# Two-layer modulated network with spatial gating, retention, pooling and feed-forward

A Trainium2 kernel in Tile, and a series of changes to it. Each change is traced through the code, then its result is given.

The kernel keeps the residual stream as eight [128, 512] tiles `self.x` and runs two layers over them, as a list of steps that each consume streamed weight units. Operands are split into high and low parts, and TensorE sums three products per pair into PSUM banks: 6 slots of tag `ps` and 2 of tag `us`. VectorE and ScalarE drain the banks, apply norms, gates and activations, and write the next operands into tag `b4`, a pool of 31 SBUF slots. Weights and parked intermediates move by DMAs on the sync queue. The framework derives the semaphore waits that the data needs from the recorded reads and writes of each tile, and a tile waits for a slot of its tag before its first write.

## The inputs

The reference program's inputs, by name, type and shape:

~~~text
x: float32 [1, 512, 1024]
c: float32 [1, 1024]
positions: int32 [1, 512]
w_ada: float32 [2, 1024, 6144]
b_ada: float32 [2, 6144]
norm1: float32 [2, 1024]
norm2: float32 [2, 1024]
w_in: float32 [2, 1024, 9216]
ws_gmlp: float32 [2, 4, 128, 128]
bs_gmlp: float32 [2, 4, 128]
vnorm_gmlp: float32 [2, 1024]
w_pool: float32 [2, 4, 256, 256]
b_pool: float32 [2, 4, 256]
pool_scale: float32 [2, 1024]
w_branch: float32 [2, 3, 1024, 1024]
w_out: float32 [2, 1024, 1024]
w_ff1: float32 [2, 1024, 4096]
w_ff2: float32 [2, 4096, 1024]
final_norm: float32 [1024]
~~~

## The kernel

This version passes the check below. Parts that the changes do not touch are left out, as marked.

~~~python
import math
from contextlib import ExitStack
import numpy as np
import concourse.bass as bass
import concourse.bacc as bacc
import concourse.tile as tile
from concourse import mybir
from concourse.bass_utils import run_bass_kernel_spmd
F32 = mybir.dt.float32
F32R = mybir.dt.float32r
I32 = mybir.dt.int32
AF = mybir.ActivationFunctionType
ALU = mybir.AluOpType
P = 128
D = 1024
S = 512
KB = D // P
DEPTH = 2
H = 4
NCH = S // P
EPS = 1e-6
WINDOWS = (2, 4, 8, 16)
PAD = 16
DFF = 4096
OFF_Q, OFF_K, OFF_V, OFF_G = 0, 512, 1024, 2048
OFF_U, OFF_VS, OFF_P, OFF_GATE = 3072, 4096, 5120, 6144
SH1, SC1, GT1, SH2, SC2, GT2 = range(6)
V_BADA = 0
V_N1 = V_BADA + DEPTH * 48
V_N2 = V_N1 + DEPTH * KB
V_FN = V_N2 + DEPTH * KB
V_VN = V_FN + KB
V_BP = V_VN + DEPTH * KB
V_PS = V_BP + DEPTH * KB
V_END = V_PS + DEPTH * KB
C_INVF = 0
C_SIGN = 1
C_RC = 2
C_END = C_RC + 4 * PAD
LOOKAHEAD = 2
UNIT_BUFS = 4
MIX_BEHIND = 3
BIG_BUFS = 31
HT = S // 2
FORMS = {"W1a": (0, 0), "W1b": (0, S), "S1": (1, 0), "S2": (1, S), "S3": (2, 0), "S4": (2, S), "W2b": (3, 0)}
ORDERED = {kb: "mid" for kb in range(2, KB - 2)} | {KB - 2: "last", KB - 1: None}
HALVES = (slice(0, S // 2), slice(S // 2, S))
def two_pi_parts(n):
    from decimal import Decimal, getcontext
    getcontext().prec = 60
    rest = Decimal("6.28318530717958647692528676655900576839433879875021164")
    parts = []
    for _ in range(n):
        e = math.floor(math.log2(abs(float(rest)))) - 11
        q = int((rest / (Decimal(2) ** e)).to_integral_value())
        part = Decimal(q) * (Decimal(2) ** e)
        parts.append(float(part))
# ... lines 58 to 75 left out
class Split:
    def __init__(self, pool, name):
        self.pool, self.name = pool, name
        self.t = {}
    def part(self, which, kb):
        key = (which, kb // 2)
        if key not in self.t:
            self.t[key] = self.pool.tile([P, 2, S], F32R, tag="b4", name=f"{self.name}_{which}{kb // 2}")
        return self.t[key][:, kb % 2, :]
    def hi(self, kb):
        return self.part("hi", kb)
    def lo(self, kb):
        return self.part("lo", kb)
    def two(self, which, k2):
        self.part(which, 2 * k2)
        return self.t[which, k2]
class Weights:
    def __init__(self, hi, lo):
        self.t = hi, lo
    def part(self, i, o, n):
        return self.t[i][:, o:o + n]
    def hi(self, o, n=P):
        return self.part(0, o, n)
    def lo(self, o, n=P):
        return self.part(1, o, n)
class Halved:
    def __init__(self, b, act):
        self.b, self.act = b, act
        self.sums = {}
    def add(self, p, f=None):
        b = self.b
        if f is None:
            f = []
            for k2 in (p, p + KB // 4):
                f.append(b.b4("f32"))
                hi, lo = (self.act.two(w, k2).bitcast(F32) for w in ("hi", "lo"))
                b.ttn(f[-1], hi, lo, ALU.add)
        upper, lower = f
        r11, r12, r21, r22 = upper[:, :, :HT], upper[:, :, HT:], lower[:, :, :HT], lower[:, :, HT:]
        raws = [b.b4("tsum").rearrange("p a (k s) -> p a k s", k=2) for _ in range(2)]
        t1, t2, t3, t4 = (raws[i // 2][:, i % 2] for i in range(4))
        b.ttn(t1, r12, r11, ALU.subtract)
        b.ttn(t2, r22, t1, ALU.subtract)
        b.ttn(t3, r22, r12, ALU.subtract)
        b.ttn(t4, r21, t2, ALU.subtract)
        for names, raw in zip((("T1", "T2"), ("T3", "T4")), raws):
            hi, lo = (b.big.tile([P, 2, 2, HT], F32R, tag="b4", name=b.name("tpart")) for _ in range(2))
            b.act(hi, raw, AF.Copy)
            b.ttn(lo, raw, hi.bitcast(F32), ALU.subtract)
            for i, n in enumerate(names):
                self.sums[n, p] = [t[:, i] for t in (hi, lo)]
# ... lines 127 to 132 left out
class Builder:
    def __init__(self, tc, ctx, ins, out, wstream, order):
# ... lines 135 to 139 left out
        self.const = ctx.enter_context(tc.tile_pool(name="const", bufs=1))
        self.big = ctx.enter_context(tc.tile_pool(name="big", bufs=BIG_BUFS))
        self.wraw = ctx.enter_context(tc.tile_pool(name="wraw", bufs=4))
        self.whl = ctx.enter_context(tc.tile_pool(name="whl", bufs=UNIT_BUFS))
        self.sums = ctx.enter_context(tc.tile_pool(name="sums", bufs=1))
        self.dram = ctx.enter_context(tc.tile_pool(name="dram", bufs=1, space=bass.MemoryType.DRAM))
        self.tmp = ctx.enter_context(tc.tile_pool(name="tmp", bufs=8))
        self.psum = ctx.enter_context(tc.tile_pool(name="psum", bufs=6, space=bass.MemoryType.PSUM))
        self.seeded = ctx.enter_context(tc.tile_pool(name="seeded", bufs=2, space=bass.MemoryType.PSUM))
        self.n_t = 0
    def in_order(self):
        e = mybir.EngineType
        return self.tc.manual_schedule(engines={e.PE, e.DVE, e.Activation})
    def name(self, s):
        self.n_t += 1
        return f"{s}_{self.n_t}"
    def tt(self, s="t", dt=F32):
        return self.tmp.tile([P, PAD + S], dt, tag="t", name=self.name(s))[:, :S]
    def padded(self, s):
        return self.tmp.tile([P, PAD + S], F32, tag="t", name=self.name(s))
    def bank(self):
        return self.psum.tile([P, S], F32, tag="ps", name=self.name("ps"))
    def ubank(self):
        return self.seeded.tile([P, S], F32, tag="us", name=self.name("us"))
    def b4(self, s):
        return self.big.tile([P, 2, S], F32, tag="b4", name=self.name(s))
    def stt(self, out, in0, sc, op0, in1, op1):
        self.nc.vector.scalar_tensor_tensor(out, in0, sc, in1, op0, op1)
    def ttn(self, out, a, b, op):
        self.nc.vector.tensor_tensor(out, a, b, op)
    def act(self, out, in_, f, **k):
        self.nc.scalar.activation(out, in_, f, **k)
    def split(self, sp, kb, src):
        self.act(sp.hi(kb), src, AF.Copy)
        self.ttn(sp.lo(kb), src, sp.hi(kb).bitcast(F32), ALU.subtract)
    def load_raw(self, key, early=False):
# ... lines 176 to 179 left out
        else:
            raw = self.wraw.tile([P, D], F32, tag="raw", name=self.name("raw"))
        self.nc.sync.dma_start(out=raw, in_=self.wstream[i])
        return raw
    def unit(self):
        return tuple(self.whl.tile([P, D], F32R, tag="w" + w, name=self.name("w" + w)) for w in ("hi", "lo"))
# ... lines 186 to 207 left out
    def load_pair(self, keys):
# ... lines 209 to 211 left out
        def make(group):
            if group == 0:
                return self.split_unit(r1)
            if group == 1:
                s = self.sums.tile([P, D], F32, tag="sum", name=self.name("sum"))
# ... lines 217 to 225 left out
        return make
    def vec(self, base, l, kb):
        c = base + l * KB + kb
        return self.vecs[:, c:c + 1]
# ... lines 230 to 242 left out
    def modv(self, l, m, kb):
        return self.mod[l][:, m * KB + kb:m * KB + kb + 1]
    def step(self, keys, fn, mods=0, ordered=None):
        self.steps.append((list(keys), fn, mods, ordered))
    def step_pending(self, keys, following):
        k, make = self.pending
        self.step(k + list(keys), make(following), ordered="first")
    def run(self, mod_queue):
# ... lines 251 to 320 left out
        load_until(len(pieces))
    def mm3(self, ps, whi, wlo, ahi, alo, start, stop, weights_stationary=True, loose=False):
        mm = self.nc.tensor.matmul
        pairs = ((whi, ahi), (whi, alo), (wlo, ahi)) if weights_stationary else \
# ... lines 325 to 328 left out
    def a_unit(self, w, act, kbs=range(KB), c0=0, width=P, ps=None, koff=0, tok=slice(0, S)):
        ps = self.bank() if ps is None else ps
        kbs = list(kbs)
        for i, kb in enumerate(kbs):
            o = (koff + i) * width + c0
            self.mm3(ps[:, tok], w.hi(o), w.lo(o), act.hi(kb)[:, tok], act.lo(kb)[:, tok],
                     i == 0, i == len(kbs) - 1)
        return ps
# ... lines 337 to 361 left out
    def setup(self):
        nc, const, ins = self.nc, self.const, self.ins
        self.x = []
        cin = self.b4("cin").rearrange("p a s -> p (a s)")[:1, :]
        nc.sync.dma_start(out=cin, in_=ins["c"])
        self.vecs = const.tile([P, V_END], F32, name="vecs")
        nc.sync.dma_start(out=self.vecs, in_=ins["vecs"])
        self.cc = const.tile([P, C_END], F32, name="cc")
        self.ones_d = const.tile([P, P], F32, name="ones_d")
        nc.vector.memset(self.ones_d, 1.0 / D)
        self.one_row = const.tile([1, P], F32, name="one_row")
        nc.vector.memset(self.one_row, 1.0)
        self.eps8 = self.b4("eps8")[:, 0, :]
        nc.vector.memset(self.eps8, KB * EPS)
        self.ones_h = const.tile([P, P], F32, name="ones_h")
        nc.vector.memset(self.ones_h, 1.0 / 256)
        self.cos = const.tile([P, S], F32, name="cos")
        self.sin = const.tile([P, S], F32, name="sin")
        self.acc = [const.tile([P, 48], F32, name=f"acc{l}") for l in range(DEPTH)]
        self.mod = [const.tile([P, 48], F32, name=f"mod{l}") for l in range(DEPTH)]
        self.cact = const.tile([P, D], F32, name="cact")
        for i in range(2):
            ps, th = self.bank(), self.tt("th")
            nc.tensor.matmul(ps, lhsT=self.one_row, rhs=cin[:, i * S:(i + 1) * S], start=True, stop=True)
            self.act(th, ps, AF.Tanh, scale=0.5)
            self.stt(self.cact[:, i * S:(i + 1) * S], th, 1.0, ALU.add, ps, ALU.mult)
    def load_x(self):
        nc = self.nc
        nc.scalar.preload_act_table(AF.Abs_reciprocal_sqrt)
        self.ms0 = ms = self.bank()
        self.rstd = self.b4("rstd")[:, 0, :]
        warm = self.bank()
        nc.tensor.matmul(warm, lhsT=self.ones_d, rhs=self.eps8, start=True, stop=True)
        nc.tensor.matmul(ms, lhsT=self.ones_d, rhs=self.eps8, start=True, stop=False)
        for kb in range(KB):
            t = self.const.tile([P, S], F32, name=f"x{kb}")
            nc.sync.dma_start(out=t, in_=self.ins["xT"][kb * P:(kb + 1) * P, :])
            self.x.append(t)
            sq = self.tt("sq")
            self.act(sq, t, AF.Square)
            if kb % 2 == 0:
                first = sq
                continue
            self.ttn(sq, first, sq, ALU.add)
            nc.tensor.matmul(ms, lhsT=self.ones_d, rhs=sq, start=False, stop=kb == KB - 1)
        for _ in range(4):
            nc.tensor.matmul(warm, lhsT=self.ones_d, rhs=self.eps8, start=True, stop=True)
    def late_consts(self):
        nc, ins = self.nc, self.ins
        self.tc.keep_in_program_order(nc.sync.dma_start(out=self.cc, in_=ins["consts"]))
        self.posi = self.tmp.tile([P, PAD + S], I32, tag="t", name="posi")[:, :S]
        self.tc.keep_in_program_order(nc.sync.dma_start(out=self.posi, in_=ins["positions"].partition_broadcast(P)))
    def rotary_tables(self):
        nc = self.nc
        C = two_pi_parts(5)
        MAGIC = 1.5 * 2.0 ** 23
        v = nc.vector
        r, n1, n2, n3 = self.tt("rot"), self.tt("rot"), self.tt("rot"), self.tt("rot")
        v.tensor_copy(r, self.posi)
        v.tensor_scalar(r, r, self.cc[:, C_INVF:C_INVF + 1], None, ALU.mult)
        def rnd(n, s):
            v.tensor_scalar(n, r, 1.0 / (2 * math.pi * s), MAGIC, ALU.mult, ALU.add)
            v.tensor_scalar(n, n, MAGIC, float(s), ALU.subtract, ALU.mult)
        def sub(n, c):
            self.stt(r, n, -c, ALU.mult, r, ALU.add)
        rnd(n1, 2.0 ** 22)
        sub(n1, C[0]); sub(n1, C[1])
# ... lines 429 to 435 left out
        v.tensor_scalar(r, r, 3.1415925, -3.1415925, ALU.min, ALU.max)
        self.stt(n1, r, -1.0, ALU.mult, r, ALU.max)
        v.tensor_scalar(n1, n1, -1.0, math.pi / 2, ALU.mult, ALU.add)
        v.tensor_scalar(n2, r, self.cc[:, C_SIGN:C_SIGN + 1], None, ALU.mult)
        self.act(self.cos, n1, AF.Sin)
        self.act(self.sin, n2, AF.Sin)
    def rsqrt(self, ms, out):
        n = ms.shape[-1]
        y, q = self.tt("rs")[:, :n], self.tt("rq")[:, :n]
        self.act(y, ms, AF.Abs_reciprocal_sqrt)
        self.ttn(q, ms, y, ALU.mult)
        self.stt(q, q, -0.5, ALU.mult, y, ALU.mult)
        self.stt(out, q, 1.5, ALU.add, y, ALU.mult)
    def norm_begin(self):
        self.ntot = None
        self.rstd = self.b4("rstd")[:, 0, :]
        self.tc.keep_in_program_order(self.nc.scalar.preload_act_table(AF.Abs_reciprocal_sqrt))
    def norm_add(self, kb, tok=slice(0, S)):
        sq = self.tt("sq")[:, tok]
        self.act(sq, self.x[kb][:, tok], AF.Square)
        if kb == 0:
            self.ntot = self.b4("ntot")[:, 0, :]
            self.nsq0 = sq
        elif kb == 1:
            self.stt(self.ntot, self.nsq0, KB * EPS, ALU.add, sq, ALU.add)
        elif kb < KB - 1:
            self.ttn(self.ntot[:, tok], self.ntot[:, tok], sq, ALU.add)
        else:
            return sq
    def norm_block(self, h, l, sc, sh, kbs, tok=slice(0, S), between=None, keep=None):
        ts = [self.tt("nt")[:, tok] for _ in kbs]
        for kb, t in zip(kbs, ts):
            self.norm_high(h, l, sc, sh, kb, tok, t)
            if keep is not None:
                self.act(keep(kb)[:, tok], t, AF.Identity, bias=self.modv(l, sh, kb))
        for i, (kb, t) in enumerate(zip(kbs, ts)):
            if between is not None and i == len(ts) - 1:
                between()
            self.norm_low(h, l, sh, kb, tok, t)
    def norm_high(self, h, l, sc, sh, kb, tok, t):
        self.stt(t, self.x[kb][:, tok], self.modv(l, sc, kb), ALU.mult, self.rstd[:, tok], ALU.mult)
        self.act(h.hi(kb)[:, tok], t, AF.Identity, bias=self.modv(l, sh, kb))
    def norm_low(self, h, l, sh, kb, tok, t):
        self.stt(h.lo(kb)[:, tok], t, self.modv(l, sh, kb), ALU.add, h.hi(kb)[:, tok].bitcast(F32), ALU.subtract)
    def layer(self, l):
# ... lines 481 to 489 left out
        def win(col):
            return ("A", "w_in", l, None, 0, col)
        def v_mm1(w, kb, t, n):
            self.mm3(st["vps"][2 * t + n], w.hi(n * S, S), w.lo(n * S, S),
                     h.hi(kb)[:, t * P:(t + 1) * P], h.lo(kb)[:, t * P:(t + 1) * P],
                     kb == 0, kb == KB - 1, weights_stationary=False)
        def v_mm(w, kb, ts):
            for t in ts:
                for n in range(2):
                    v_mm1(w, kb, t, n)
        def v_last():
            st["v"] = self.dram.tile([NCH, P, D], F32, tag="v", name=self.name("v"))
            for t in range(NCH):
                vt = self.b4("v")
                for n in range(2):
                    self.act(vt[:, n, :], st["vps"][2 * t + n], AF.Copy)
                nc.sync.dma_start(out=st["v"][t], in_=vt.rearrange("p a s -> p (a s)"))
        def v_startup(kb):
            def f(w, mod1=None, mod2=None, wnext=None, tail=None):
                if kb == 0:
                    st["vps"] = [self.ubank() if i < 2 else self.bank() for i in range(2 * NCH)]
                    h0, h1 = HALVES
                    ms, rs = self.ms0, self.rstd
                    t = self.tt("nt")[:, h0]
                    def ready():
                        self.rsqrt(ms[:, h0], rs[:, h0])
                        self.norm_high(h, l, SC1, SH1, 0, h0, t)
                    w, low = w(ready)
                    low()
                    self.norm_low(h, l, SH1, 0, h0, t)
                    self.rsqrt(ms[:, h1], rs[:, h1])
                    self.norm_block(h, l, SC1, SH1, (0,), h1, mod1)
                    banks = [(t, n) for t in range(NCH) for n in range(2)]
                    for half in (banks[:4], banks[4:]):
                        for i in range(3):
                            for t, n in half:
                                a = (h.hi if i < 2 else h.lo)(0)[:, t * P:(t + 1) * P]
                                nc.tensor.matmul(st["vps"][2 * t + n], lhsT=a,
                                                 rhs=w.part(1 if i == 1 else 0, n * S, S),
                                                 start=i == 0, stop=False)
                    mod2()
                    return wnext(lambda: None)
                else:
                    t = self.tt("nt")
                    self.norm_high(h, l, SC1, SH1, kb, slice(0, S), t)
                    w, low = w
                    low()
                    if mod1 is not None:
                        mod1()
                    self.norm_low(h, l, SH1, kb, slice(0, S), t)
                got = None
                if mod2 is not None:
                    mod2()
                    got = wnext(lambda: None)
                if tail is not None:
                    tail()
                v_mm(w, kb, range(NCH))
                if kb == KB - 1:
                    v_last()
                return got
            return f
        def v_following(i, units, between=None):
            if i == 0:
                st["vps"] = [None] * (2 * NCH)
            elif i == 2:
                return self.norm_block(h, l, SC1, SH1, (2,))
            self.norm_block(h, l, SC1, SH1, (0, 1), HALVES[i], between)
            def group(kb, t, n):
                def f():
                    if kb == 0:
                        st["vps"][2 * t + n] = self.ubank() if t == 0 else self.bank()
                    v_mm1(units[kb], kb, t, n)
                return f
            return [group(kb, t, n) for kb in range(2) for t in (2 * i, 2 * i + 1) for n in range(2)]
        def v_step(kb):
            def f(w):
                if kb < KB - 1:
                    self.norm_block(h, l, SC1, SH1, (kb + 1,))
                v_mm(w, kb, range(NCH))
                if kb == KB - 1:
                    v_last()
            return f
        def vkey(kb):
            return ("K", "w_in", l, None, kb, OFF_V)
        if l == 0:
            for kb in range(KB):
                self.step([vkey(kb)], v_startup(kb))
        else:
            self.step_pending([vkey(0), vkey(1)], v_following)
            for kb in range(2, KB):
                self.step([vkey(kb)], v_step(kb), ordered=ORDERED[kb])
        def vs_step(n, k2):
            def f(w):
                if k2 == 0:
                    st["gps"] = [self.bank() for _ in range(NCH)]
                    if n == 0:
                        st["vg"] = [self.b4("vg") for _ in range(NCH)]
                        if l == 0:
                            self.late_consts()
                            self.rotary_tables()
                        pin = self.tc.keep_in_program_order
                        mix = self.b4("mix")
                        self.wsT, self.bbc = (mix[:, i, :].rearrange("p (h s) -> p h s", h=H) for i in range(2))
                        pin(nc.sync.dma_start(out=self.wsT, in_=self.ins["wsT"][l]))
                        pin(nc.sync.dma_start(out=self.bbc, in_=self.ins["bs"][l:l + 1].partition_broadcast(P)))
                        nc.gpsimd.affine_select(self.wsT, self.wsT, pattern=[[0, H], [1, P]], base=0,
                                                channel_multiplier=-1, compare_op=ALU.is_ge, fill=0.0)
                if n == 1 and k2 in (0, 2):
                    hx.add(k2 // 2)
                for t in range(NCH):
                    for i in range(2):
                        kb = 2 * k2 + i
                        self.mm3(st["gps"][t], w.hi(i * S, S), w.lo(i * S, S),
                                 h.hi(kb)[:, t * P:(t + 1) * P], h.lo(kb)[:, t * P:(t + 1) * P],
                                 kb == 0, kb == KB - 1, weights_stationary=False)
                if k2 == 3:
                    for t in range(NCH):
                        self.act(st["vg"][t][:, n, :], st["gps"][t], AF.Gelu_apprx_tanh)
                    self.vs_stats(n, st)
            return f
        for n in range(2):
            for k2 in range(4):
                self.step([("K2", "w_in", l, None, k2, OFF_VS + n * S)], vs_step(n, k2), mods=0)
        def qk_step(hd, what):
            def f(w):
                if what == "q":
                    if hd % 2 == 0:
                        self.dec = self.b4("dec")
                        nc.sync.dma_start(out=self.dec, in_=self.ins["decay"][:, hd:hd + 2, :])
                    vh = self.b4("vh").rearrange("p a (b e) -> p (a b) e", b=2)
                    nc.sync.dma_start(out=vh, in_=st["v"][:, :, hd * 256:(hd + 1) * 256].rearrange("t p e -> p t e"))
                    st["v", hd] = vh
                ps = self.a_unit(w, h)
                r, m = self.tt("qk" + what), self.tt("m")
                self.ttn(r, ps, self.cos, ALU.mult)
                self.ttn(m[:64], ps[64:], self.sin[64:], ALU.mult)
                self.ttn(m[64:], ps[:64], self.sin[:64], ALU.mult)
                self.ttn(r, r, m, ALU.add)
                st[what] = r
            return f
        def g_step(hd, e):
            def f(w):
                ps = self.a_unit(w, h)
                if e == 0:
                    st["sg", hd] = self.b4("sg")
                t = self.tt("tg")
                self.act(t, ps, AF.Tanh, scale=0.5)
                self.stt(st["sg", hd][:, e, :], t, 1.0, ALU.add, ps, ALU.mult)
            return f
        def scores(hd):
            q, k = st.pop("q"), st.pop("k")
            sc = []
            for j in range(NCH):
                ps = self.bank()
                w = S - j * P
                nc.tensor.matmul(ps[:, :w], lhsT=k[:, j * P:(j + 1) * P], rhs=q[:, j * P:], start=True, stop=True)
                if j == 0:
                    t = self.b4("sc")
                    a = t[:, 0, :]
                elif j == 1:
                    a = t[:, 1, :w]
                elif j == 2:
                    t = self.b4("sc")
                    a = t[:, 0, :w]
                else:
# ... lines 655 to 658 left out
        def attend(hd):
            sc = st.pop(("sc", hd))
            ops = []
            sq = []
# ... lines 663 to 689 left out
                def kf(w, hd=hd):
                    if hd > 0:
                        attend(hd - 1)
                    qk_step(hd, "k")(w)
                self.step([win(OFF_K + hd * P)], kf)
                def g0(w, hd=hd):
                    if hd > 0:
                        attend_norm(hd - 1)
                    g_step(hd, 0)(w)
                self.step([win(OFF_G + hd * 256)], g0)
                def gf(w, hd=hd):
                    g_step(hd, 1)(w)
                    scores(hd)
                self.step([win(OFF_G + hd * 256 + P)], gf)
        hx = Halved(self, h)
        parked = self.dram.tile([2, KB // 2, P, D], F32, tag="merged", name=self.name("parked"))
        def recall(n, k2):
            merged[k2] = self.b4("merged")
            nc.sync.dma_start(out=merged[k2].rearrange("p a s -> p (a s)"), in_=parked[n, k2])
        def gate_step(n, k2):
            def f(form):
                hooks = {}
                if n == 0 and k2 == 1:
                    attend(H - 1)
                    hooks["W1b"] = lambda: attend_norm(H - 1)
                g = self.b4("gate")
                def tanh(out, in_):
                    self.act(out, in_, AF.Tanh, scale=0.5)
                self.pair(form, hx, g, tanh, hooks)
                tanh(g[:, :, HT:], g[:, :, HT:])
                for i in range(2):
                    st["gate", 2 * k2 + i] = g[:, i, :]
                if (n, k2) in ((0, 1), (2, 0)):
                    recall(0 if n == 2 else 1, 0)
            return f
        def branch_step(n, y, c):
            def f(w):
                k2, i = c // 2, c % 2
                if n == 1 and i == 0:
                    merged[k2] = self.b4("merged")
                if n != 1 and i == 0 and k2 + 1 < KB // 2:
                    recall(0 if n == 2 else 1, k2 + 1)
                ps = self.a_unit(w, y)
                t = st.pop(("gate", c))
                m = merged[k2][:, i, :]
                if n == 1:
                    self.stt(m, t, 1.0, ALU.add, ps, ALU.mult)
                else:
                    self.stt(t, t, 1.0, ALU.add, ps, ALU.mult)
                    self.ttn(m, m, t, ALU.add)
                if n == 2:
                    self.split(mrg, c, m)
                elif i == 1:
                    nc.sync.dma_start(out=parked[n, k2], in_=merged[k2].rearrange("p a s -> p (a s)"))
            return f
        def gates(n, k2, mods=0):
            c = OFF_GATE + n * D + 2 * k2 * P
            self.step([("pair", win(c), win(c + P))], gate_step(n, k2), mods=mods)
        def branch(n, y, mods=0):
            ahead = 2 if n == 0 else 1
            for k2 in range(ahead):
                gates(n, k2, mods)
            for k2 in range(KB // 2):
                for c in (2 * k2, 2 * k2 + 1):
                    self.step([("A", "w_branch", l, n, 0, c * P)], branch_step(n, y, c), mods=mods)
                if k2 + ahead < KB // 2:
                    gates(n, k2 + ahead, mods)
        def u_step(c):
            def f(w):
                ps = self.a_unit(w, h)
                st["gu", c] = gu = self.tt("gu")
                self.act(gu, ps, AF.Gelu_apprx_tanh)
                for e in range(KB) if c == KB - 1 else ():
                    if e >= c - MIX_BEHIND:
                        mix_step(e)
                if c < KB - 1 and c >= MIX_BEHIND:
                    mix_step(c - MIX_BEHIND)
            return f
        def mix_step(c):
            g = c // 2
            mx = self.bank()
            for t in range(NCH):
                nc.tensor.matmul(mx[:, t * P:(t + 1) * P],
                                 lhsT=st["vg"][t][:, c // 4, (c % 4) * P:(c % 4) * P + P],
                                 rhs=st["wsr"][t // 2][:, t % 2, g * P:(g + 1) * P], start=True, stop=True)
            y = self.tt("ysg")
            bb = self.bbc[:, g, :].unsqueeze(1).to_broadcast([P, NCH, P])
            self.stt(y.rearrange("p (a s) -> p a s", a=NCH), mx.rearrange("p (a s) -> p a s", a=NCH),
                     self.vec(V_VN, l, c), ALU.mult, bb, ALU.add)
            self.ttn(y, y, st.pop(("gu", c)), ALU.mult)
            self.split(ysgu, c, y)
        for c in range(KB):
            self.step([win(OFF_U + c * P)], u_step(c), mods=1)
        branch(1, ysgu, mods=1)
        retention()
        branch(0, yret, mods=1 if l == 0 else 0)
        def p_step(c):
            def f(w):
                ps = self.a_unit(w, h)
                g = c // 2
                wd = WINDOWS[g]
                pt, w0, w1 = (self.padded("pool") for _ in range(3))
                pwork = (w0, w1)
                nc.gpsimd.memset(pt[:, :PAD], 0.0)
                self.act(pt[:, PAD:], ps, AF.Copy)
                src, n, i = pt, 1, 0
                while n < wd:
                    dst = pwork[i % 2]
                    self.ttn(dst[:, n:], src[:, n:], src[:, :PAD + S - n], ALU.add)
                    if n * 2 < wd:
                        nc.vector.memset(dst[:, :n], 0.0)
                    src, n, i = dst, n * 2, i + 1
                o = pwork[i % 2][:, PAD:]
                self.stt(o, src[:, PAD:], 1.0 / wd, ALU.mult, pt[:, PAD:], ALU.subtract)
                rc = self.cc[:, C_RC + g * PAD:C_RC + (g + 1) * PAD]
                f16 = self.tt("f16")[:, :PAD]
                self.ttn(f16, src[:, PAD:2 * PAD], rc, ALU.mult)
                self.ttn(o[:, :PAD], f16, pt[:, PAD:2 * PAD], ALU.subtract)
                self.split(pooled, c, o)
            return f
        def wpool_step(c0):
            def f(w):
                for gg in range(2):
                    g = c0 // 2 + gg
                    for e in range(2):
                        c = 2 * g + e
                        ps = self.a_unit(w, pooled, kbs=(2 * g, 2 * g + 1), c0=e * P, width=256, koff=2 * gg)
                        t = self.tt("yp")
                        nc.vector.tensor_scalar(t, ps, self.vec(V_BP, l, c), self.vec(V_PS, l, c), ALU.add, ALU.mult)
                        self.split(ypool, c, t)
            return f
        for c in range(KB):
# ... lines 822 to 831 left out
        def residual(g, c, ps, tok=slice(0, S)):
            self.stt(self.x[c][:, tok], ps[:, tok], self.modv(l, g, c), ALU.mult, self.x[c][:, tok], ALU.add)
        def res_step(act, g, c, last):
            def f(w):
                if last and c == 0:
                    self.norm_begin()
                ps = self.a_unit(w, act)
                residual(g, c, ps)
                if last:
                    self.norm_add(c)
            return f
        def res_last(act, g, following):
            def f(w6, w7, *units):
                h0, h1 = HALVES
                a, b = KB - 2, KB - 1
                ms = [None, None]
                def unit(w, tok, kbs=range(KB), ps=None):
                    ps = self.bank() if ps is None else ps
                    for kb in kbs:
                        o = kb * P
                        self.mm3(ps[:, tok], w.hi(o), w.lo(o), act.hi(kb)[:, tok],
                                 act.lo(kb)[:, tok], kb == 0, kb == KB - 1)
                    return ps
                def stat(i, rhs, start):
                    if start:
                        ms[i] = self.bank()
                    tok = HALVES[i]
                    nc.tensor.matmul(ms[i][:, tok], lhsT=self.ones_d, rhs=rhs, start=start, stop=not start)
                p6 = unit(w6, h0)
                residual(g, a, p6, h0)
                self.norm_add(a, h0)
                p7 = unit(w7, h0)
                residual(g, b, p7, h0)
                sq = self.norm_add(b, h0)
                p6 = unit(w6, h1, range(0, 6))
                stat(0, self.ntot[:, h0], True)
                stat(0, sq, False)
                self.rsqrt(ms[0][:, h0], self.rstd[:, h0])
                unit(w6, h1, range(6, KB), p6)
                p7 = unit(w7, h1)
                def last_blocks():
                    nonlocal sq
                    residual(g, a, p6, h1)
                    sq6 = self.tt("sq")[:, h1]
                    self.act(sq6, self.x[a][:, h1], AF.Square)
                    residual(g, b, p7, h1)
                    sq = self.norm_add(b, h1)
                    self.ttn(self.ntot[:, h1], self.ntot[:, h1], sq6, ALU.add)
                groups = following(0, units, last_blocks)
                cut = 5 * len(groups) // 16 + (2 if units == () else 1)
                for emit in groups[:cut]:
                    emit()
                stat(1, self.ntot[:, h1], True)
                stat(1, sq, False)
                self.rsqrt(ms[1][:, h1], self.rstd[:, h1])
                for emit in groups[cut:]:
                    emit()
                for emit in following(1, units):
                    emit()
                if following.__name__ != "final":
                    following(2, units)
            return f
        def res_steps(keys, act, g, last):
            n = KB - 2 if last else KB
            for c in range(n):
                self.step([keys[c]], res_step(act, g, c, last), mods=0 if last else 1)
            if last:
                self.pending = (keys[n:], lambda following: res_last(act, g, following))
        res_steps([("A", "w_out", l, None, 0, c * P) for c in range(KB)], mrg, GT1, True)
        h2 = Split(self.big, f"hh{l}")
        h2x = Halved(self, h2)
        hid = [Split(self.big, f"hid{l}_{q}") for q in range(4)]
        whole = {}
        def keep(kb):
            if kb // 2 not in whole:
                whole[kb // 2] = self.b4("h32")
            return whole[kb // 2][:, kb % 2, :]
        def norm2(kbs, *a):
            self.norm_block(h2, l, SC2, SH2, kbs, *a, keep=keep)
        def act2(q, c, ps):
            r, s = self.tt("r"), self.tt("s")
            self.act(r, ps, AF.Relu)
            self.act(s, r, AF.Square)
            self.split(hid[q], c, s)
        def ff1_mm(w, kb, c, tok=slice(0, S)):
            self.mm3(st["fps"][c][:, tok], w.hi(c * P), w.lo(c * P),
                     h2.hi(kb)[:, tok], h2.lo(kb)[:, tok], kb == 0 and tok.start == 0, kb == KB - 1)
        def ff1_following(i, units, between=None):
            if i == 0:
                st["fps"] = [None] * KB
            elif i == 2:
                return norm2((2,))
            norm2((0, 1), HALVES[i], between)
            def group(kb, c):
                def f():
                    if kb == 0 and i == 0:
                        st["fps"][c] = self.ubank() if c < 2 else self.bank()
                    ff1_mm(units[kb], kb, c, HALVES[i])
                return f
            order = [(kb, c) for kb in range(2) for c in range(KB - 1)] + [(0, KB - 1), (1, KB - 1)]
            return [group(kb, c) for kb, c in order]
        def ff1_kb(kb):
            def f(w):
                if kb < KB - 1:
                    norm2((kb + 1,))
                for p in range(2):
                    if kb == 5 + p:
                        h2x.add(p, (whole.pop(p), whole.pop(p + 2)))
                cs = [*range(2, KB), 0, 1]
                for c in cs:
                    ff1_mm(w, kb, c)
                if kb == KB - 1:
                    for c in cs:
                        act2(0, c, st["fps"][c])
            return f
        def ff1_step(q, c):
            def f(w):
                act2(q, c, self.a_unit(w, h2))
            return f
        def wff1(q, c):
            return ("A", "w_ff1", l, None, 0, q * D + c * P)
        def ff1_pair(q, k2):
            def f(form):
                y = self.b4("pair")
                relu = lambda out, in_: self.act(out, in_, AF.Relu)
                self.pair(form, h2x, y, relu)
                relu(y[:, :, HT:], y[:, :, HT:])
                self.act(y, y, AF.Square)
                hi, lo = (hid[q].two(w, k2) for w in ("hi", "lo"))
                self.act(hi, y, AF.Copy)
                self.ttn(lo, y, hi.bitcast(F32), ALU.subtract)
            return f
        def ff1(q, k2s):
            for k2 in k2s:
                if q == 1 and k2 < 2:
                    for c in (2 * k2, 2 * k2 + 1):
                        self.step([wff1(q, c)], ff1_step(q, c))
                else:
                    self.step([("pair", wff1(q, 2 * k2), wff1(q, 2 * k2 + 1))], ff1_pair(q, k2))
        def ff2(q):
            res_steps([("A", "w_ff2", l, None, q * D, c * P) for c in range(KB)], hid[q], GT2, q == 3)
        def fkey(kb):
            return ("K", "w_ff1", l, None, kb, 0)
        self.step_pending([fkey(0), fkey(1)], ff1_following)
        for kb in range(2, KB):
            self.step([fkey(kb)], ff1_kb(kb), ordered=ORDERED[kb])
        ff1(1, (0, 1))
        ff2(0)
        ff1(1, (2, 3))
        ff1(2, (0,))
        ff2(1)
        ff1(2, (1, 2, 3))
        ff1(3, (0,))
        ff2(2)
        ff1(3, (1, 2, 3))
        ff2(3)
    def vs_stats(self, n, st):
        nc = self.nc
        if n == 0:
            st["vss"] = self.const.tile([P, 5 * NCH], F32, name=self.name("vss"))
        ss = st["vss"]
        ms, y, q, s0 = (ss[:, i * NCH:(i + 1) * NCH] for i in range(1, 5))
        junk = self.b4("junk")[:, 0, :]
        for t in range(NCH):
            a = st["vg"][t][:, n, :]
            acc = (s0 if n == 0 else ss)[:, t:t + 1]
            nc.vector.tensor_tensor_reduce(out=junk, in0=a, in1=a, scale=1.0, scalar=0.0, op0=ALU.mult, op1=ALU.add,
                                           accum_out=acc)
        if n == 0:
            return
        self.ttn(ss[:, :NCH], ss[:, :NCH], s0, ALU.add)
        nc.vector.tensor_scalar(ms, ss[:, :NCH], 1.0 / D, EPS, ALU.mult, ALU.add)
        self.act(y, ms, AF.Abs_reciprocal_sqrt)
        self.ttn(q, ms, y, ALU.mult)
        self.stt(q, q, -0.5, ALU.mult, y, ALU.mult)
        self.stt(y, q, 1.5, ALU.add, y, ALU.mult)
        st["wsr"] = [self.b4("wsr") for _ in range(2)]
        for t in range(NCH):
            nc.vector.tensor_scalar(st["wsr"][t // 2][:, t % 2, :], self.wsT.rearrange("p h s -> p (h s)"),
                                    y[:, t:t + 1], None, ALU.mult)
    def final(self, i, units, between=None):
        nc = self.nc
        tok = HALVES[i]
        def pair(k2):
            def f():
                t = self.b4("fo")[:, :, tok]
                for j in range(2):
                    kb = 2 * k2 + j
                    self.stt(t[:, j, :], self.x[kb][:, tok], self.vecs[:, V_FN + kb:V_FN + kb + 1], ALU.mult,
                             self.rstd[:, tok], ALU.mult)
                o = self.out[k2 * 2 * P:(k2 + 1) * 2 * P, tok].rearrange("(a p) s -> p a s", p=P)
                nc.sync.dma_start(out=o, in_=t)
            return f
        pair(0)()
# ... lines 1026 to 1028 left out
    def build(self):
# ... lines 1030 to 1039 left out
        for m in mods[:2]:
            self.load_unit(m, early=True)()
        for kb in range(1, KB):
            k, f, *rest_ = self.steps[kb]
            self.steps[kb] = ([mods[2 * kb], mods[2 * kb + 1]] + k, f, *rest_)
        self.run(rest)
def n_units():
    per = 9216 // P + 3 * KB + 2 + KB + 2 * (DFF // P) + 48
    return DEPTH * per
# ... lines 1049 to 1067 left out
def cols(v):
    return np.ascontiguousarray(v).reshape(-1, P).T
SHAPES = {
# ... lines 1071 to 1074 left out
def build_program():
    nc = bacc.Bacc("TRN2", target_bir_lowering=False, num_devices=1, dynamic_dma_scratch_size=1024)
    ins = {k: nc.dram_tensor(f"in_{k}", s, dt, kind="ExternalInput").ap() for k, (s, dt) in SHAPES.items()}
    wstream = nc.dram_tensor("in_weights", (n_units(), P, D), F32, kind="ExternalInput").ap()
    out = nc.dram_tensor("out_0_dram", (D, S), F32, kind="ExternalOutput").ap()
# ... lines 1080 to 1099 left out
def kernel(**inputs):
    a = {k: np.asarray(v) for k, v in inputs.items()}
    nc, order = build_program()
    r = run_bass_kernel_spmd(nc, [pack(a, order)], core_ids=[0])
    return np.ascontiguousarray(r.results[0]["out_0_dram"].T)[None]
~~~

## The check

Each version is built for the chip and then run in the instruction-level simulator with its race detector on. The run must end, and the outputs must be finite and agree with the reference within bounds. A version can fail by a data race (a PSUM bank conflict among them), a semaphore race, a deadlock, NaN or inf, wrong values, a read of memory that it has not written, or a refusal by the build. The simulator fills memory that was never written with NaN and refuses most reads of bytes that still belong to an earlier tile. Tile gives a tile its slot at its first write; tiles of one tag take their slots in the order in which the code first writes them, while other ready work may be reordered; a deadlock over slots is found when the kernel is built.

## Change 1, to the kernel above

~~~diff
--- before.py
+++ after.py
@@ -925,7 +925,7 @@
             def group(kb, c):
                 def f():
                     if kb == 0 and i == 0:
-                        st["fps"][c] = self.ubank() if c < 2 else self.bank()
+                        st["fps"][c] = self.ubank() if c >= KB - 2 else self.bank()
                     ff1_mm(units[kb], kb, c, HALVES[i])
                 return f
             order = [(kb, c) for kb in range(2) for c in range(KB - 1)] + [(0, KB - 1), (1, KB - 1)]
~~~

The change gives the two `ubank()` slots of the first feed-forward step to columns 6 and 7 of `st["fps"]`, and `bank()` slots to columns 0 to 5. Two things are to be checked: whether both `us` slots are free when columns 6 and 7 are first written, and whether `stat(1, ...)` can obtain a `ps` bank for `ms[1]` after the first `cut` groups hold theirs.

The printed takers of tag `us` before this step in layer 0 are `st["vps"][0]` and `st["vps"][1]`, which `v_last` copies out with `AF.Copy`. In `order`, counted from 0, column 6 stands at position 6 and column 7 at position 14. `cut` is 5 * 16 // 16 + 1 = 6, so both lie in `groups[cut:]`, and the `us` slots play no part before `stat(1, ...)`.

The first six groups are (0, 0) to (0, 5), and each now calls `self.bank()`. Tag `ps` has 6 slots. `p6`, `p7` and `ms[0]` have been read by `residual` and `rsqrt` and return theirs, so the six columns take all 6. Then `ms[i] = self.bank()` for i = 1 asks for a seventh.

A column's bank is released by the Relu of `act2` in the last `ff1_kb` step. That column first needs matmuls on `h2` in `HALVES[1]`, whose `norm_high` reads `self.rstd[:, h1]`. Only `self.rsqrt(ms[1][:, h1], self.rstd[:, h1])` writes those values, and `ms[1]` is waiting for a column's bank. The circle is closed, so the build finds a deadlock.

Verdict: it deadlocks.

Result: the version deadlocked.

~~~text
DeadlockException: Deadlock detected!
Tile raw_885_5607 (needed by I-5608, InstDMACopy from kernel.py::182) is waiting for a slot of tag 'raw' of pool 'wraw' (bufs=4); all of that tag's slots are held by raw_869_5493, raw_872_5499, raw_876_5534, raw_881_5572.
Tile ps_860_5386 (needed by I-5387, InstMatmult from kernel.py::859) is waiting for a slot of tag 'ps' of pool 'psum' (bufs=6); all of that tag's slots are held by ps_854_5362, ps_855_5366, ps_856_5370, ps_857_5374, ps_858_5378, ps_859_5382.
If the tiles on a line above must be live at the same time, raise bufs= for their tag or give some of them another tag.
  line 1102, in kernel: nc, order = build_program()
  line 1081, in build_program: with tile.TileContext(nc, schedule_with_timeline_sim=True) as tc:
~~~

## Change 2, to the kernel above

~~~diff
--- before.py
+++ after.py
@@ -985,21 +985,15 @@
         ff2(2)
         ff1(3, (1, 2, 3))
         ff2(3)
-    def vs_stats(self, n, st):
+    def vs_stats(self, l, st):
         nc = self.nc
-        if n == 0:
-            st["vss"] = self.const.tile([P, 5 * NCH], F32, name=self.name("vss"))
-        ss = st["vss"]
-        ms, y, q, s0 = (ss[:, i * NCH:(i + 1) * NCH] for i in range(1, 5))
-        junk = self.b4("junk")[:, 0, :]
+        ss = self.const.tile([P, 4 * NCH], F32, name=self.name("vss"))
+        ms, y, q = ss[:, NCH:2 * NCH], ss[:, 2 * NCH:3 * NCH], ss[:, 3 * NCH:]
+        junk = self.b4("junk").rearrange("p a s -> p (a s)")
         for t in range(NCH):
-            a = st["vg"][t][:, n, :]
-            acc = (s0 if n == 0 else ss)[:, t:t + 1]
+            a = st["vg"][t].rearrange("p a s -> p (a s)")
             nc.vector.tensor_tensor_reduce(out=junk, in0=a, in1=a, scale=1.0, scalar=0.0, op0=ALU.mult, op1=ALU.add,
-                                           accum_out=acc)
-        if n == 0:
-            return
-        self.ttn(ss[:, :NCH], ss[:, :NCH], s0, ALU.add)
+                                           accum_out=ss[:, t:t + 1])
         nc.vector.tensor_scalar(ms, ss[:, :NCH], 1.0 / D, EPS, ALU.mult, ALU.add)
         self.act(y, ms, AF.Abs_reciprocal_sqrt)
         self.ttn(q, ms, y, ALU.mult)
~~~

The change rewrites `vs_stats` to reduce both halves of each `st["vg"][t]` in one pass and to take `l` as first parameter; its call in `vs_step` stays the same. Two things are to be checked: whether both halves of `st["vg"][t]` are written before every call of `vs_stats` reads them, and whether the four column groups of the smaller `vss` tile stay disjoint.

`vs_step` writes `st["vg"][t][:, n, :]` for one n when `k2 == 3`, and then calls `self.vs_stats(n, st)`. At n = 0 each of the four tiles has columns 0 to 511 written; columns 512 to 1023 get their Gelu four steps later, at n = 1. The early return `if n == 0:` is gone, and `a` is now all 1024 columns. `vg` comes from tag `b4`, whose slots pass from tile to tile, and taking a slot writes nothing. The first `tensor_tensor_reduce` of the n = 0 call therefore reads 512 columns that are still an earlier tile's bytes, and the simulator refuses that read.

The 16 columns of `ss` are disjoint: sums in 0 to 3, `ms` in 4 to 7, `y` in 8 to 11, `q` in 12 to 15. The body never uses `l`, so receiving `n` there changes nothing.

What breaks is the simulator's rule on foreign bytes. On a chip the n = 1 call would replace `st["wsr"]` with tiles computed from a fresh `ss` before `mix_step` reads it.

Verdict: it reads memory that it has not written, or goes out of bounds.

Result: the version read memory that it had not written, or went out of bounds.

~~~text
RuntimeError: Attempt to read data for sbuf tensor vg_99_581 (id: 113) accessed memory that's potentially conflicting with
  - raw_45_250 (line 165, 
~~~

## Change 3, to the kernel above

~~~diff
--- before.py
+++ after.py
@@ -39,7 +39,6 @@
 C_END = C_RC + 4 * PAD
 LOOKAHEAD = 2
 UNIT_BUFS = 4
-MIX_BEHIND = 3
 BIG_BUFS = 31
 HT = S // 2
 FORMS = {"W1a": (0, 0), "W1b": (0, S), "S1": (1, 0), "S2": (1, S), "S3": (2, 0), "S4": (2, S), "W2b": (3, 0)}
@@ -605,7 +604,8 @@
                 if k2 == 3:
                     for t in range(NCH):
                         self.act(st["vg"][t][:, n, :], st["gps"][t], AF.Gelu_apprx_tanh)
-                    self.vs_stats(n, st)
+                    if n == 1:
+                        self.vs_stats(l, st)
             return f
         for n in range(2):
             for k2 in range(4):
@@ -757,27 +757,21 @@
         def u_step(c):
             def f(w):
                 ps = self.a_unit(w, h)
-                st["gu", c] = gu = self.tt("gu")
+                gu = self.tt("gu")
                 self.act(gu, ps, AF.Gelu_apprx_tanh)
-                for e in range(KB) if c == KB - 1 else ():
-                    if e >= c - MIX_BEHIND:
-                        mix_step(e)
-                if c < KB - 1 and c >= MIX_BEHIND:
-                    mix_step(c - MIX_BEHIND)
-            return f
-        def mix_step(c):
-            g = c // 2
-            mx = self.bank()
-            for t in range(NCH):
-                nc.tensor.matmul(mx[:, t * P:(t + 1) * P],
-                                 lhsT=st["vg"][t][:, c // 4, (c % 4) * P:(c % 4) * P + P],
-                                 rhs=st["wsr"][t // 2][:, t % 2, g * P:(g + 1) * P], start=True, stop=True)
-            y = self.tt("ysg")
-            bb = self.bbc[:, g, :].unsqueeze(1).to_broadcast([P, NCH, P])
-            self.stt(y.rearrange("p (a s) -> p a s", a=NCH), mx.rearrange("p (a s) -> p a s", a=NCH),
-                     self.vec(V_VN, l, c), ALU.mult, bb, ALU.add)
-            self.ttn(y, y, st.pop(("gu", c)), ALU.mult)
-            self.split(ysgu, c, y)
+                g = c // 2
+                mx = self.bank()
+                for t in range(NCH):
+                    nc.tensor.matmul(mx[:, t * P:(t + 1) * P],
+                                     lhsT=st["vg"][t][:, c // 4, (c % 4) * P:(c % 4) * P + P],
+                                     rhs=st["wsr"][t // 2][:, t % 2, g * P:(g + 1) * P], start=True, stop=True)
+                y = self.tt("ysg")
+                bb = self.bbc[:, g, :].unsqueeze(1).to_broadcast([P, NCH, P])
+                self.stt(y.rearrange("p (a s) -> p a s", a=NCH), mx.rearrange("p (a s) -> p a s", a=NCH),
+                         self.vec(V_VN, l, c), ALU.mult, bb, ALU.add)
+                self.ttn(y, y, gu, ALU.mult)
+                self.split(ysgu, c, y)
+            return f
         for c in range(KB):
             self.step([win(OFF_U + c * P)], u_step(c), mods=1)
         branch(1, ysgu, mods=1)
@@ -937,11 +931,10 @@
                 for p in range(2):
                     if kb == 5 + p:
                         h2x.add(p, (whole.pop(p), whole.pop(p + 2)))
-                cs = [*range(2, KB), 0, 1]
-                for c in cs:
+                for c in range(KB):
                     ff1_mm(w, kb, c)
                 if kb == KB - 1:
-                    for c in cs:
+                    for c in range(KB):
                         act2(0, c, st["fps"][c])
             return f
         def ff1_step(q, c):
@@ -985,21 +978,15 @@
         ff2(2)
         ff1(3, (1, 2, 3))
         ff2(3)
-    def vs_stats(self, n, st):
+    def vs_stats(self, l, st):
         nc = self.nc
-        if n == 0:
-            st["vss"] = self.const.tile([P, 5 * NCH], F32, name=self.name("vss"))
-        ss = st["vss"]
-        ms, y, q, s0 = (ss[:, i * NCH:(i + 1) * NCH] for i in range(1, 5))
-        junk = self.b4("junk")[:, 0, :]
+        ss = self.const.tile([P, 4 * NCH], F32, name=self.name("vss"))
+        ms, y, q = ss[:, NCH:2 * NCH], ss[:, 2 * NCH:3 * NCH], ss[:, 3 * NCH:]
+        junk = self.b4("junk").rearrange("p a s -> p (a s)")
         for t in range(NCH):
-            a = st["vg"][t][:, n, :]
-            acc = (s0 if n == 0 else ss)[:, t:t + 1]
+            a = st["vg"][t].rearrange("p a s -> p (a s)")
             nc.vector.tensor_tensor_reduce(out=junk, in0=a, in1=a, scale=1.0, scalar=0.0, op0=ALU.mult, op1=ALU.add,
-                                           accum_out=acc)
-        if n == 0:
-            return
-        self.ttn(ss[:, :NCH], ss[:, :NCH], s0, ALU.add)
+                                           accum_out=ss[:, t:t + 1])
         nc.vector.tensor_scalar(ms, ss[:, :NCH], 1.0 / D, EPS, ALU.mult, ALU.add)
         self.act(y, ms, AF.Abs_reciprocal_sqrt)
         self.ttn(q, ms, y, ALU.mult)
~~~

The change makes `vs_stats` one full-width pass called only at `n == 1`, moves the mixing into `u_step`, and walks the `st["fps"]` columns in plain order. Two things are to be checked: whether every `st["vg"]` half and `wsr` tile is written before its readers, and whether the new order of `act2` frees PSUM banks in time for the tiles that follow.

`vs_step` writes `[:, 0, :]` of the four `vg` tiles at n = 0, k2 = 3 and `[:, 1, :]` at n = 1, k2 = 3. `vs_stats` is called only after the second, so its 1024-column reduction reads two written halves of 512. Four `tensor_scalar` calls then fill `st["wsr"][t // 2][:, t % 2, :]`, two tiles of two halves. The `u_step` steps are appended after the eight `vs_step` steps, and their indices `c // 4`, `t % 2` and `(g + 1) * P` up to 512 stay inside what is written. `gu` is written by the Gelu of the step that multiplies by it, and the two banks `ps` and `mx` are both read within that step.

`ff1_following` gives all eight columns their slots, 2 of `us` and 6 of `ps`, and `ff1_kb` takes none. At kb = 7 `act2` now drains columns 0 and 1 first; the Relu on column 2 frees the first `ps` slot for the `a_unit` of `ff1_step(1, 0)`. That Relu needs earlier matmuls and a `tmp` tile, but no new bank. The eight `hid[0]` tiles precede later `b4` tiles in either order, so no wait turns back on itself.

Verdict: it passes the check.

Result: the version passed the check.

## Change 4, to the kernel above

~~~diff
--- before.py
+++ after.py
@@ -605,7 +605,8 @@
                 if k2 == 3:
                     for t in range(NCH):
                         self.act(st["vg"][t][:, n, :], st["gps"][t], AF.Gelu_apprx_tanh)
-                    self.vs_stats(n, st)
+                    if n == 1:
+                        self.vs_stats(l, st)
             return f
         for n in range(2):
             for k2 in range(4):
@@ -985,21 +986,15 @@
         ff2(2)
         ff1(3, (1, 2, 3))
         ff2(3)
-    def vs_stats(self, n, st):
+    def vs_stats(self, l, st):
         nc = self.nc
-        if n == 0:
-            st["vss"] = self.const.tile([P, 5 * NCH], F32, name=self.name("vss"))
-        ss = st["vss"]
-        ms, y, q, s0 = (ss[:, i * NCH:(i + 1) * NCH] for i in range(1, 5))
-        junk = self.b4("junk")[:, 0, :]
+        ss = self.const.tile([P, 4 * NCH], F32, name=self.name("vss"))
+        ms, y, q = ss[:, NCH:2 * NCH], ss[:, 2 * NCH:3 * NCH], ss[:, 3 * NCH:]
+        junk = self.b4("junk").rearrange("p a s -> p (a s)")
         for t in range(NCH):
-            a = st["vg"][t][:, n, :]
-            acc = (s0 if n == 0 else ss)[:, t:t + 1]
+            a = st["vg"][t].rearrange("p a s -> p (a s)")
             nc.vector.tensor_tensor_reduce(out=junk, in0=a, in1=a, scale=1.0, scalar=0.0, op0=ALU.mult, op1=ALU.add,
-                                           accum_out=acc)
-        if n == 0:
-            return
-        self.ttn(ss[:, :NCH], ss[:, :NCH], s0, ALU.add)
+                                           accum_out=ss[:, t:t + 1])
         nc.vector.tensor_scalar(ms, ss[:, :NCH], 1.0 / D, EPS, ALU.mult, ALU.add)
         self.act(y, ms, AF.Abs_reciprocal_sqrt)
         self.ttn(q, ms, y, ALU.mult)
~~~

The change calls `vs_stats` only after the second half of `vg`, where one reduction over the whole row replaces two half-row reductions and their sum. Two things are to be checked: whether both halves of each `st["vg"][t]` are written when that single call reads them, and whether `ss[:, :NCH]` holds the full sum, apart from `ms`, `y` and `q`.

`self.act(st["vg"][t][:, n, :], st["gps"][t], AF.Gelu_apprx_tanh)` runs for four values of t at n = 0, k2 = 3 and again at n = 1, k2 = 3. The call of `vs_stats` stands below the second of these loops, under `if n == 1:`. Each tile then has 2 * 512 = 1024 written columns, exactly those that `a` covers. The framework has both activations in the tile's access history, so the VectorE reduction waits for them.

`ss` has 4 * 4 = 16 columns. The four reductions put one sum of 1024 squares each into columns 0 to 3. `ms` takes 4 to 7, `y` 8 to 11 and `q` 12 to 15, so no group overlaps another. The scale `1.0 / D` has D = 1024, which matches the width of the sum, and the partial sum `s0` disappears together with its addition. `junk` spans a whole `b4` tile of 1024 columns, as wide as `in0`.

`y` then scales both `wsr` tiles once per layer. The `u_step` steps that call `mix_step` are appended later and read those finished tiles.

Verdict: it passes the check.

Result: the version passed the check.

## Change 5, on top of change 3

~~~diff
--- before.py
+++ after.py
@@ -604,8 +604,7 @@
                 if k2 == 3:
                     for t in range(NCH):
                         self.act(st["vg"][t][:, n, :], st["gps"][t], AF.Gelu_apprx_tanh)
-                    if n == 1:
-                        self.vs_stats(l, st)
+                    self.vs_stats(n, st)
             return f
         for n in range(2):
             for k2 in range(4):
~~~

The change removes the `n == 1` condition in `vs_step`, so that `vs_stats` is called after each half of `vg`, with `n` as its first argument. Two things are to be checked: whether the whole row of `st["vg"][t]` is written at each call of `vs_stats`, and whether `st["wsr"]` holds the scales of the full sum when `u_step` reads it.

At n = 0, k2 = 3 the loop over t fills `st["vg"][t][:, 0, :]`, 512 of the 1024 columns of each tile. With the condition gone, `self.vs_stats(n, st)` follows directly. In the version it starts from, `vs_stats` has no early return and takes `a` as `st["vg"][t].rearrange("p a s -> p (a s)")`, the whole row. The writes to `[:, 1, :]` belong to the step n = 1, k2 = 3, four steps further on. Until then that half of the `b4` slot holds bytes of the tile that had the slot before. The reduction for t = 0 reads them, and the simulator refuses the read.

`st["wsr"]` by itself would hold. The n = 1 call makes a new `ss`, sums all 1024 columns into its columns 0 to 3 and rebinds `st["wsr"]` to two new tiles, and the `u_step` steps come after it. The argument `n` lands in `l`, which the body never reads.

A chip would thus compute unused scales at n = 0 and correct ones at n = 1; it is the simulator's rule on foreign bytes that is broken.

Verdict: it reads memory that it has not written, or goes out of bounds.

Result: the version read memory that it had not written, or went out of bounds.

~~~text
RuntimeError: Attempt to read data for sbuf tensor vg_99_581 (id: 113) accessed memory that's potentially conflicting with
  - raw_45_250 (line 164, 
~~~
